# A change to a kernel

A Trainium2 kernel in raw Bass. Each change is traced through the code before it is run; then its result is given, and at the end why.

## The inputs

From the reference program:

~~~python
D_MODEL = 2048
BATCH = 1
SEQ = 256
DEPTH = 2
D_MIX = D_MODEL
RET_HEADS = 4
RET_DIM = D_MIX // 4
RET_HEAD_DIM = RET_DIM // RET_HEADS
RET_CHUNK = 128
ROPE_BASE = 10000.0
HG_HEADS = 4
HG_DIM = D_MIX // 4
HG_HEAD_DIM = HG_DIM // HG_HEADS
HG_CHUNK = 64
M_DIM = D_MIX - RET_DIM - HG_DIM
M_HEAD_DIM = 64
M_HEADS = M_DIM // M_HEAD_DIM
M_GROUPS = 2
M_STATE = 128
M_CONV = 4
M_CHUNK = 128
M_CONV_DIM = M_DIM + 2 * M_GROUPS * M_STATE
D_FF = 4 * D_MODEL
DEEPNORM_ALPHA = (2 * DEPTH) ** 0.25
DEEPNORM_BETA = (8 * DEPTH) ** -0.25
LN_EPS = 1e-5
RMS_EPS = 1e-6
N_ADA = 6
IN_SPLITS = (RET_DIM, RET_DIM, RET_DIM, RET_DIM,
             HG_DIM, HG_DIM, HG_DIM, HG_DIM,
             M_DIM, M_CONV_DIM, M_HEADS)
IN_COLS = 4 * RET_DIM + 4 * HG_DIM + M_DIM + M_CONV_DIM + M_HEADS
kernel_name = "hymba_style_ret_hgrn2_ssd_deepnorm_adaln"
_drawn_inputs = setup_inputs
def setup_inputs(seed: int = 0) -> dict:
    key = jax.random.key(seed)
    ks = jax.random.split(key, 20)
    f32 = jnp.float32
    nrm = lambda k, shp, s: jax.random.normal(k, shp, f32) * s
    dt0 = jnp.exp(jax.random.uniform(ks[12], (DEPTH, M_HEADS), f32, math.log(1e-3), math.log(1e-1)))
    return {
        "x": nrm(ks[0], (BATCH, SEQ, D_MODEL), 1.0),
        "c": nrm(ks[1], (BATCH, D_MODEL), 1.0),
        "positions": jnp.tile(jnp.arange(SEQ, dtype=jnp.int32)[None], (BATCH, 1)),
        "lb_logits": nrm(ks[2], (DEPTH, HG_DIM), 0.1),
        "w_in": nrm(ks[3], (DEPTH, D_MODEL, IN_COLS), D_MODEL ** -0.5),
        "w_out": nrm(ks[4], (DEPTH, D_MIX, D_MODEL), D_MIX ** -0.5 * DEEPNORM_BETA),
        "w_ada": nrm(ks[5], (DEPTH, D_MODEL, N_ADA * D_MODEL), 0.3 * D_MODEL ** -0.5),
        "b_ada": nrm(ks[6], (DEPTH, N_ADA * D_MODEL), 0.02),
        "ln_g": 1.0 + nrm(ks[7], (DEPTH, 2, D_MODEL), 0.02),
        "ln_b": nrm(ks[8], (DEPTH, 2, D_MODEL), 0.02),
        "hg_norm_w": 1.0 + nrm(ks[9], (DEPTH, HG_DIM), 0.02),
        "m_conv_w": nrm(ks[10], (DEPTH, M_CONV, M_CONV_DIM), M_CONV ** -0.5),
        "m_conv_b": nrm(ks[11], (DEPTH, M_CONV_DIM), 0.02),
        "m_dt_bias": dt0 + jnp.log(-jnp.expm1(-dt0)),
        "m_a_log": jnp.log(jax.random.uniform(ks[13], (DEPTH, M_HEADS), f32, 1.0, 16.0)),
        "m_d": 1.0 + nrm(ks[14], (DEPTH, M_HEADS), 0.02),
        "m_norm_w": 1.0 + nrm(ks[15], (DEPTH, M_DIM), 0.02),
        "w1": nrm(ks[16], (DEPTH, D_MODEL, D_FF), D_MODEL ** -0.5),
        "w2": nrm(ks[17], (DEPTH, D_FF, D_MODEL), D_FF ** -0.5 * DEEPNORM_BETA),
    }
def setup_inputs(seed=0):
    import zlib
    import numpy as np
    out = dict(_drawn_inputs(seed))
    spreads = {}
    factors = {'lb_logits': 5.962, 'hg_norm_w': 8.0, 'm_conv_b': 5.687, 'm_d': 8.0, 'm_norm_w': 7.327}
    for name, (base, spread) in spreads.items():
        noise = np.random.default_rng([zlib.crc32(name.encode()), seed]).standard_normal(out[name].shape)
        drawn = base * np.exp(spread * noise) if base else spread * noise
        out[name] = __import__('jax').numpy.asarray(drawn.astype(out[name].dtype))
    for name, factor in factors.items():
        out[name] = (out[name] * factor).astype(out[name].dtype)
    return out
~~~

## The kernel

This version passes the check below. Parts that the changes do not touch are left out, as marked.

~~~python
import math
from contextlib import ExitStack
import numpy as np
import concourse.bass as bass
from concourse import mybir
ALU = mybir.AluOpType
ACT = mybir.ActivationFunctionType
AX = mybir.AxisListType
F32 = mybir.dt.float32
F32R = mybir.dt.float32r
BF16 = mybir.dt.bfloat16
I32 = mybir.dt.int32
ds = bass.ds
P = 128
D = 2048
SEQ = 256
DEPTH = 2
KT = D // P
DFF = 4 * D
IN_COLS = 6672
UW = 1024
RAW_SLOTS, W_SLOTS, ADR_SLOTS = 9, 6, 3
# ... lines 23 to 30 stand in the diff
ADA_LAG = 5
NPASS = 25
NUNIT = NPASS * KT
FF0 = 9
TAIL, LAST_TAIL = 4, 6
H_AT = {0: 0, 1: 1, 2: 2, 4: 3, 6: 4, 8: 5, 10: 6, 12: 7}
RES_AT = {4: (0, 0), 5: (0, 1), 7: (1, 0), 8: (1, 1), 10: (2, 0), 11: (2, 1), 14: (3, 0), 15: (3, 1)}
BY_POOL = [[], []]
GROUPS = 4
ALPHA = (2 * DEPTH) ** 0.25
# ... lines 41 to 47 stand in the diff
ADA_AT = [{}, {}]
ADA_DUE = [{due: q for q, _, due in plan} for plan in ADA_PLAN]
for plan, at_ in zip(ADA_PLAN, ADA_AT):
    for q_, n0, due in plan:
# ... lines 52 to 60 left out
K_ID, K_TRI, K_DG = 0, 128, 128 + 384
# ... lines 62 to 90 left out
def hybrid_trunk(nc, x, c, positions, lb_logits, w_in, w_out, w_ada, b_ada, ln_g, ln_b, hg_norm_w,
                 m_conv_w, m_conv_b, m_dt_bias, m_a_log, m_d, m_norm_w, w1, w2, consts, out):
    with ExitStack() as ctx:
        place = {"at": (nc.sbuf_base + 63) // 64 * 64}
        def sb(name, shape, dt=F32, at=None):
            size = int(np.prod(shape[1:])) * (2 if dt == BF16 else 4)
            if at is None:
                at = place["at"]
                place["at"] += (size + 31) // 32 * 32
            t = nc.alloc_sbuf_tensor_at(name, shape, dt, offset=at)
            return t
        base = place["at"]
        X = sb("X", [P, 2, D])
# ... lines 104 to 115 left out
        ACC = sb("ACC", [P, UW])
        K = sb("K", [P, K_KEEP])
# ... lines 118 to 123 left out
        CT = sb("CT", [P, KT])
# ... lines 125 to 129 left out
        SC = sb("SC", [P, 2, KT])
        SH = sb("SH", [P, 2, KT])
# ... lines 132 to 149 left out
        DTC = sb("DTC", [P, 2, 2, 16])
# ... lines 151 to 158 left out
        def W(name, kb, shape, dt=F32):
            return sb(name, shape, dt, at=w_at + kb * KB)
# ... lines 161 to 201 left out
        TM[3] = TM[2]
        HJ = W("HJ", 0, [P, P])
        LNG = W("LNG", 8, [P, D])
        GB = W("GB", 16, [P, D])
# ... lines 206 to 212 stand in the diff
        LMs = sb("LMs", [P, 1024], at=t2l_at + 12 * KB)
        FREQ = W("FREQ", 12, [P, 64])
        POSI = sb("POSI", [P, 2], I32, at=w_at + 13 * KB)
        POSF = W("POSF", 14, [P, 2])
# ... lines 217 to 223 left out
        PS = ctx.enter_context(nc.psum_tensor("PS", [P, 8, 512], F32))
        PB = [PS[:, i, :] for i in range(8)]
        class Signal:
            def __init__(self, name, per=0, first=0):
                self.sem = ctx.enter_context(nc.semaphore(name))
                self.per, self.first = per, first
            def at(self, layer, count):
                return self.first + layer * self.per + count
# ... lines 232 to 240 left out
        ada_sum = Signal("ada_sum", 12, 4)
        ada_cols = Signal("ada_cols", 12, 4)
# ... lines 243 to 250 left out
        hT_tx = Signal("hT_tx", 32)
# ... lines 252 to 329 left out
        pro_T = Signal("pro_T")
        pro_pt = Signal("pro_pt")
        pro_act = Signal("pro_act")
        pro_c = Signal("pro_c")
        pro_cT = Signal("pro_cT")
# ... lines 335 to 340 stand in the diff
        order = {e: Signal(f"{e}_order") for e in ("act", "dve", "pool")}
        class Order:
            def __init__(self, eng, sig):
                self.eng, self.sig, self.n = eng, sig, 0
# ... lines 345 to 358 left out
        ones = K[:, K_TRI + P:K_TRI + P + 1]
# ... lines 360 to 368 left out
        turned = [q for q, _, due in sorted(ADA_PLAN[0], key=lambda x: x[2]) if q % 12 // 2 not in (2, 5)
                  and due not in (50, 92)]
        def width(p):
            return 528 if p == 3 else UW
        def bank(p, b):
            return PB[4 * (p % 2) + b]
        def work(p, b):
            return PB[4 * (1 - p % 2) + b]
# ... lines 377 to 383 left out
            return ff_sum.at(layer, 8 * g - 4 + 2 * (a + 1))
        def is_gate(q):
            return q % 12 // 2 in (2, 5)
        def cols_at(layer, q):
# ... lines 388 to 394 stand in the diff
        def ada_arrived(a):
            return ada_in[adr_slot(a)].sem, 16 * ((a - 64) // ADR_SLOTS + 1)
        def ada_added(a):
            return 2 + len(BY_VECTOR) + a - 64 + 1
        def pro_slot(a):
            if a >= PRO_ROUNDS * PRO_SLOTS:
                i = (a - PRO_ROUNDS * PRO_SLOTS) % (PRO_SLOTS - RAW_SLOTS)
                rounds = PRO_ROUNDS + (a - PRO_ROUNDS * PRO_SLOTS) // (PRO_SLOTS - RAW_SLOTS) + 1
                return RAW2[:, i, :], raw2_in[i].sem, 16 * rounds
            i, rounds = a % PRO_SLOTS, a // PRO_SLOTS + 1
            if i < RAW_SLOTS:
# ... lines 406 to 420 stand in the diff
            before = sum(u <= n for u in BY_POOL[layer])
            if by_pool(layer, n):
                return lo_pool.sem, lo_pool.at(layer, before)
            return lo_done.sem, lo_done.at(layer, n + 1 - before)
# ... lines 425 to 430 left out
        def unit_width(n):
            return width(n // KT) if n < FF0 * KT else UW
        def bc(ap, shape):
            return ap.broadcast_to(shape)
        block = ctx.enter_context(nc.Block())
        @block.sync
        def _(sp):
            def ada_load(a):
                q, k = divmod(a, 16)
                if a >= 64 + ADR_SLOTS:
                    sp.wait_ge(ada_mac.sem, ada_added(a - ADR_SLOTS))
                row, col = ADA_SEQ[q] // 12 * D + k * P, ADA_SEQ[q] % 12 * UW
                sp.dma_start(ADR[:, adr_slot(a), :], w_ada_r[row:row + P, col:col + UW]
                             ).then_inc(ada_in[adr_slot(a)].sem, 16)
            def raw_load(layer, n, src):
                slot = raw_slot(layer, n)
                if layer == 0 and n < RAW_SLOTS:
                    sp.wait_ge(*pro_used((PRO_ROUNDS - 1) * PRO_SLOTS + n))
# ... lines 449 to 455 left out
            for a in range(64):
                if a >= PRO_SLOTS:
                    sp.wait_ge(*pro_used(pro_before(a)))
                dst, arrived, _ = pro_slot(a)
# ... lines 460 to 465 left out
                sp.dma_start(dst, src).then_inc(arrived, 16)
                for n in UNITS_AFTER.get(a, ()):
                    raw_load(0, n, w_in_r[n * P:(n + 1) * P, COL0[0]:COL0[0] + UW])
            for layer in range(DEPTH):
                for p in range(FF0):
                    for kt in range(KT):
# ... lines 472 to 476 left out
                        else:
                            src = w_out_r[ds(layer * D + OUT_ORDER[kt] * P, P), (p - 7) * UW:(p - 6) * UW]
# ... lines 479 to 481 left out
                for g in range(GROUPS):
                    for m in range(4 * KT):
                        s, kt = divmod(m, KT)
# ... lines 485 to 488 left out
                        elif s < 2:
                            src = w1_r[ds(layer * D + kt * P, P), ds(g * D + s * UW, UW)]
                        else:
                            src = w2_r[ds(layer * DFF + g * D + kt * P, P), (s - 2) * UW:(s - 1) * UW]
# ... lines 493 to 495 left out
            for i in range(8):
                r, ch = divmod(i, 4)
                sp.wait_ge(x_out.sem, i + 1)
                cols = slice(ch * 512, (ch + 1) * 512)
                sp.dma_start(out_r[:, r, cols], X[:, r, cols]).then_inc(out_done.sem, 16)
            sp.wait_ge(out_done.sem, 16 * 8)
        @block.gpsimd
        def _(pool):
            link = Order(pool, order["pool"])
            pool.memset(EPS[:, :], LN_EPS)
# ... lines 506 to 511 stand in the diff
            pool.memset(NMR[:, :], 0.0).then_inc(x_ready.sem, 6)
            pool.wait_ge(hi_done.sem, hi_done.at(0, 16))
            for dst, src in ((LMs[:, :], consts[:, K_LM:K_LM + 1024]), (MLR[:, :], consts[:, K_ML:K_LM]),
                             (K[:, K_DG:], consts[:, K_DG:K_KEEP])):
                pool.dma_start(dst, src).then_inc(pro_k.sem, 16)
            def add_y(layer, k, half):
                for b in range(4):
                    r, col = b // 2, half * UW + (b % 2) * 512
                    pool.wait_ge(gated.sem, gated.at(layer, k + b + 1))
                    xc = X[:, r, col:col + 512]
                    pool.tensor_tensor(xc, xc, Y4[:, b, :], ALU.add).then_inc(x_add.sem, 1)
# ... lines 523 to 527 left out
            def load_gate_bias(layer, s, half):
                pool.dma_start(GB[:, half * UW:(half + 1) * UW],
                               b_ada[ds(layer, 1), (2 + 3 * s) * D + half * UW:(2 + 3 * s) * D + (half + 1) * UW
                                     ].squeeze(0).partition_broadcast(P)).then_inc(gb_in[half].sem, 16)
            for layer in range(DEPTH):
                for p in range(FF0):
                    for kt in range(KT):
                        at, n = (p, kt), p * KT + kt
                        if p in (2, 3) and kt in HG_X1:
                            i = (p - 2) * 4 + HG_X1.index(kt)
                            h, t = divmod(i, 2)
# ... lines 539 to 542 left out
                            pool.tensor_tensor(E2[:, i % 2, 0:7, :], E2[:, i % 2, 0:7, :],
                                               bc(kk.unsqueeze(1), [P, 7, P]), ALU.mult).then_inc(hg_ek.sem, 1)
# ... lines 545 to 580 left out
        def _(act):
            link = Order(act, order["act"])
# ... lines 583 to 604 left out
            act.activation(E16[:, :], PB[0][:, 0:KT], ACT.Exp, scale=-1.0).then_inc(pro_act.sem, 1)
            for dst, src in loads:
                act.dma_start(dst, src, allow_slow_non_contiguous=True).then_inc(pro_in.sem, 16)
            act.wait_ge(pro_T.sem, 1)
# ... lines 609 to 614 stand in the diff
            act.activation(SIN[:, :, :], ANG[:, :, :], ACT.Sin).then_inc(pro_act.sem, 1)
            act.activation(S2[:, :, :], ANG[:, :, :], ACT.Sin, scale=0.5).then_inc(pro_act.sem, 1)
            def hi_split(layer, n):
                w, k = unit_width(n), raw_slot(layer, n)
                act.wait_ge(raw_in[k].sem, raw_landed(layer, n))
                act.wait_ge(unit_done.sem, unit_done.at(layer, n + 1) - W_SLOTS)
                act.activation(WH[:, wh_slot(layer, n), 0:w], RAW[:, k, 0:w], ACT.Copy).then_inc(hi_done.sem, 1)
            def t_out(tt_, src, k, dst, hi_sig, scale, bias):
                for j in range(2):
                    s = scale[:, j:j + 1] if scale is not None else 1.0
                    b = bias[:, j:j + 1] if bias is not None else 0.0
                    cols = src[:, j * SEQ:(j + 1) * SEQ]
                    act.activation(tt_[:, (k + j) % 4, :], cols, ACT.Identity, bias=b, scale=s)
                    act.activation(dst[:, j, :], cols, ACT.Identity, bias=b, scale=s).then_inc(hi_sig.sem, 1)
            def h_tiles(layer, s, b):
                if layer == 0 and s == 0 and b in (0, 4):
                    act.wait_ge(pro_cols.sem, 1 + b // 4)
                elif b == (6 if layer == 0 and s == 0 else 0):
                    act.wait_ge(cols_set.sem, cols_set.at(layer, s + 1))
                if b == 0:
                    act.wait_ge(xT_first.sem, xT_first.at(layer, s + 1))
                for j in range(2):
                    if b or j:
                        act.wait_ge(xT.sem, xT.at(layer, 8 * s + b + 1))
                    kt = 2 * b + j
                    cols = x_bank(layer, s, kt)[:, j * SEQ:(j + 1) * SEQ]
                    bias, scale = SH[:, s, kt:kt + 1], SC[:, s, kt:kt + 1]
                    act.activation(HTh[:, kt, :], cols, ACT.Identity, bias=bias, scale=scale).then_inc(hT_hi.sem, 1)
                    if kt >= 4:
                        act.wait_ge(hT_ready.sem, hT_ready.at(layer, 16 * s + kt - 3))
                    act.activation(TX[:, kt % 4, :], cols, ACT.Identity, bias=bias, scale=scale
                                   ).then_inc(hT_tx.sem, 1)
# ... lines 647 to 654 left out
            def rsqrt(layer, k, cols):
                act.wait_ge(rs_in.sem, rs_in.at(layer, k))
                act.activation(RA[:, 0:cols], RV[:, 0:cols], ACT.Sqrt).then_inc(rs_act.sem, 1)
            def ln_sqrt(count, r0, r1):
                act.wait_ge(rs_in.sem, count)
                act.activation(RA[:, r0:r1], MV[:, r0:r1, 1], ACT.Sqrt, bias=EPS[:, 0:1]).then_inc(rs_act.sem, 1)
            def scale_ln(layer, s):
                act.wait_ge(ln_gb_in.sem, ln_gb_in.at(layer, 32 * (s + 1)))
                act.activation(LNG[:, :], LNG[:, :], ACT.Copy, scale=ALPHA)
                act.activation(LNB[:, :], LNB[:, :], ACT.Copy, scale=ALPHA).then_inc(ln_scaled.sem, 1)
# ... lines 665 to 680 left out
            def evacuate(layer, p):
                act.wait_ge(unit_done.sem, unit_done.at(layer, KT * (p + 1)))
                halves = [(r, h) for r in range(2) for h in range(2)]
                if p == 0:
                    act.activation(QT[:, 0:2, :], bank(0, 0)[:, :], ACT.Copy)
                    act.activation(QT[:, 2:4, :], bank(0, 1)[:, :], ACT.Copy)
                    act.activation(EQ[:, 0:4, :], bank(0, 2)[:, :], ACT.Sigmoid)
                    ins = act.activation(EQ[:, 4:8, :], bank(0, 3)[:, :], ACT.Sigmoid)
                elif p in (1, 5):
                    val, gate = (V, SG) if p == 1 else (RVv, RSG)
                    for r in range(2):
                        act.activation(val[:, r, :], bank(p, 2 * r)[:, :], ACT.Copy)
                    for r in range(2):
                        ins = act.activation(gate[:, r, :], bank(p, 2 * r + 1)[:, :], ACT.Silu)
                elif p == 2:
                    for b in range(4):
                        ins = act.activation(U[:, 2 * b:2 * b + 2, :], bank(2, b)[:, :], ACT.Copy)
                elif p == 3:
                    act.activation(BU[:, 0:2, :], bank(3, 0)[:, :], ACT.Copy)
                    act.activation(BU[:, 2:4, :], bank(3, 1)[:, :], ACT.Copy)
                    ins = act.activation(DTR[:, :], bank(3, 2)[0:16, 0:SEQ], ACT.Copy)
                elif p == 4:
                    act.wait_ge(t2_ready.sem, t2_ready.at(layer, 4))
                    for r, h in halves:
                        ins = act.activation(QK[:, r, h * 512:(h + 1) * 512], bank(4, 2 * r + h)[:, :], ACT.Copy)
# ... lines 706 to 709 left out
            def conv_tap3(layer, p, src, dst, first, count):
                act.wait_ge(set_free.sem, set_free.at(layer, p + 1))
                for j in range(count):
                    t = first + j
                    act.activation(dst[:, j, :], src[:, j, :], ACT.Identity, bias=cCB[:, t:t + 1],
                                   scale=cCW[:, 3, t:t + 1]).then_inc(cv_in.sem, 1)
            def hg_out(layer, i, p):
                h, t = divmod(i, 2)
                act.wait_ge(hg_o.sem, hg_o.at(layer, i + 1))
                o = work(p, 2)[:, 0:P]
# ... lines 720 to 732 stand in the diff
                    for kt in range(KT):
                        n = p * KT + kt
                        if (W_SLOTS if layer else PRO_SPLITS) <= n + AHEAD < FF0 * KT + 2:
                            hi_split(layer, n + AHEAD)
                        at = (p, kt)
                        if layer and p == 0 and kt % 2 == 0 and kt < 14:
                            h_tiles(layer, 0, kt // 2 + 1)
                        if layer == 0 and at == (0, 10):
                            h_tiles(0, 0, 7)
                        if at == (1, 3) and layer == 0:
                            for r in range(2):
                                act.activation(X[:, r, :], X[:, r, :], ACT.Copy, scale=ALPHA)
# ... lines 745 to 751 left out
                        if at == (1, 9):
                            act.wait_ge(hg_logT.sem, hg_logT.at(layer, 1))
                            act.activation(LFh[:, 0, :], work(1, 0)[:, :], ACT.Copy)
                            act.activation(LFh[:, 1, :], work(1, 1)[:, :], ACT.Copy).then_inc(hg_log.sem, 1)
                        if p in (2, 3) and kt in HG_X1:
                            i = (p - 2) * 4 + HG_X1.index(kt)
# ... lines 758 to 764 left out
                        if (p, kt - 1) in HG_O:
                            hg_out(layer, HG_O.index((p, kt - 1)), p)
                        if p in (2, 3) and kt in HG_M and HG_M.index(kt) % 2:
# ... lines 768 to 771 left out
                            act.activation(SX[:, :], work(p, 0)[:, 0:P], ACT.Copy).then_inc(hg_sx.sem, 1)
# ... lines 773 to 800 left out
                        if at == (4, 12):
                            act.wait_ge(dt_cum.sem, dt_cum.at(layer, 1))
                            act.activation(CUMh[:, :], CUM[:, :], ACT.Copy).then_inc(cum_hi.sem, 1)
                            act.wait_ge(dt_rows.sem, dt_rows.at(layer, 1))
                            act.activation(DTC[:, :, :, :], work(4, 2)[:, 0:64], ACT.Copy).then_inc(dt_ready.sem, 1)
                        if p == 5 and kt in M_ARG:
# ... lines 807 to 812 left out
                            for e in range(2):
                                hd = 2 * i + e
                                cb = work(5, 2 + i % 2)[:, e * SEQ:(e + 1) * SEQ]
                                act.activation(MW[:, i % 2, e, 0:SEQ], cb, ACT.Relu, scale=-1.0,
                                               bias=DTC[:, 0, 1, hd:hd + 1])
                                ins = act.activation(MW[:, i % 2, e, SEQ:384], cb[:, P:SEQ], ACT.Relu, scale=-1.0,
                                                     bias=DTC[:, 1, 1, hd:hd + 1])
# ... lines 820 to 823 left out
                        if at == (6, 4):
# ... lines 825 to 828 left out
                            act.activation(RKT[:, 2:4, :], work(6, 3)[:, :], ACT.Copy).then_inc(r_Te.sem, 1)
# ... lines 830 to 849 left out
                for g in range(GROUPS):
                    def take_out(k, after, src):
# ... lines 852 to 857 left out
                        act.activation(FS[:, k % 2, :], src, ACT.Copy).then_inc(ff_out.sem, 1)
                    def square_high(k):
                        act.wait_ge(ff_sq.sem, ff_sq.at(layer, g * 8 + k + 1))
                        act.activation(T2h[:, 2 * k:2 * k + 2, :], SQ[:, k % 2, :], ACT.Copy).then_inc(ff_hi.sem, 1)
# ... lines 862 to 882 left out
        def _(dve):
            link = Order(dve, order["dve"])
            tt, ts, stt = dve.tensor_tensor, dve.tensor_scalar, dve.scalar_tensor_tensor
            def ada_mul(a):
# ... lines 887 to 889 left out
                if k == 0:
                    dve.wait_ge(ada_sum.sem, q)
# ... lines 892 to 896 left out
            def ada_out(sum_count, col, bank_ap):
                dve.wait_ge(ada_sum.sem, sum_count)
                tt(ADA[:, ds(col, 8)], bank_ap[:, 0:8], PT[:, ds(col, 8)], ALU.add).then_inc(ada_cols.sem, 1)
            def gate_out(q, p):
                layer, s, half = q // 12, q % 12 // 6, q % 2
                dve.wait_ge(ada_sum.sem, ADA_POS[q] + 1)
# ... lines 903 to 906 left out
                ins.then_inc(ada_cols.sem, 1)
            def conditioning_out(q, p, b):
                if is_gate(q):
                    gate_out(q, p)
                elif q in turned:
                    dve.wait_ge(ada_sum.sem, ADA_POS[q] + 1)
                    at = 4 * (1 - p % 2) + 2
                    dve.tensor_reduce(TOTAL[:, :], PS[:, at:at + 2, :].rearrange("p b (i k) -> p (b i) k", k=P), AX.X,
                                      ALU.add).then_inc(ada_total.sem, 1)
                    dve.wait_ge(ada_total.sem, turned.index(q) + 1)
                    tt(ADA[:, ds(q * 8, 8)], TOTAL[:, :], PT[:, ds(q * 8, 8)], ALU.add).then_inc(ada_cols.sem, 1)
# ... lines 918 to 929 left out
            def tables():
# ... lines 931 to 935 left out
                dve.wait_ge(pro_pt.sem, 1)
# ... lines 937 to 944 left out
                ts(ANG[:, :, :], ANG[:, :, :], 3.1415925, -3.1415925, ALU.min, ALU.max).then_inc(pro_dve.sem, 1)
# ... lines 946 to 967 left out
            def h_lo(layer, s, b):
                for kt in (2 * b, 2 * b + 1):
                    t_lo(TX, hT_tx, hT_tx.at(layer, 16 * s + kt + 1), kt, HTh[:, kt, :], HTl[:, kt, :], hT_ready)
# ... lines 971 to 974 left out
            def newton(count, var, eps, rr, ra):
                dve.wait_ge(rs_act.sem, count)
# ... lines 977 to 980 left out
            def rms(layer, k, cols, width_):
                ts(RV[:, 0:cols], SSQ[:, 0:cols], 1.0 / width_, RMS_EPS, ALU.mult, ALU.add).then_inc(rs_in.sem, 1)
                newton(rs_act.at(layer, k), RV[:, 0:cols], 0.0, RR[:, 0:cols], RA[:, 0:cols]).then_inc(rs_out.sem, 1)
# ... lines 984 to 988 left out
            def quarter(layer, s, i, p, k, passes):
# ... lines 990 to 998 left out
                tt(xc, xc, Y4[:, i, :], ALU.add).then_inc(x_add.sem, 1)
# ... lines 1000 to 1006 left out
            def norm(r, c0, c1):
                xc = X[:, r, c0:c1]
                ts(xc, xc, MV[:, r, 0:1], RR[:, r:r + 1], ALU.subtract, ALU.mult).then_inc(x_ready.sem, 1)
# ... lines 1010 to 1014 left out
            def layer_norm(layer, s, p, k, passes, gate, n):
                dve.wait_ge(ada_cols.sem, cols_at(layer, gate))
# ... lines 1017 to 1030 left out
            def last_layer_norm(layer, p, k, passes, gate):
# ... lines 1032 to 1037 left out
                def rest(ch):
                    xc, cols = X[:, 0, ch * 512:(ch + 1) * 512], slice(ch * 512, (ch + 1) * 512)
                    stt(xc, xc, RR[:, 0:1], LNB[:, cols], ALU.mult, ALU.add).then_inc(ln_mul.sem, 1)
                def finish(ch):
                    xc, cols = X[:, 0, ch * 512:(ch + 1) * 512], slice(ch * 512, (ch + 1) * 512)
                    dve.wait_ge(ln_mul.sem, ch + 1)
                    stt(xc, LNG[:, cols], NMR[:, 0:1], xc, ALU.mult, ALU.add).then_inc(x_out.sem, 1)
                def finish_low(ch):
                    xc = X[:, 1, ch * 512:(ch + 1) * 512]
                    dve.wait_ge(ln_w.sem, ch + 1)
                    stt(xc, xc, RR[:, 1:2], work(p, ch)[:, :], ALU.mult, ALU.add).then_inc(x_out.sem, 1)
                dve.wait_ge(ada_cols.sem, cols_at(layer, gate))
# ... lines 1050 to 1067 left out
                ts(DIAG[:, :], ident, NMR[:, 1:2], None, ALU.mult).then_inc(ln_diag.sem, 1)
# ... lines 1069 to 1077 left out
            def residual(layer, s, ch, part):
                cols = slice(ch * 512, (ch + 1) * 512)
# ... lines 1080 to 1088 left out
            def gate_y(layer, p, k, half, passes, gate):
                dve.wait_ge(unit_done.sem, passes)
                dve.wait_ge(ada_cols.sem, cols_at(layer, gate))
# ... lines 1092 to 1101 left out
            def square_sum(layer, g, k):
# ... lines 1103 to 1105 left out
                tt(y, y, PS[:, b0:b0 + 2, 0:SEQ], ALU.add).then_inc(ff_sum.sem, 1)
# ... lines 1107 to 1112 left out
            def sub_layer_cols(layer, s):
                a0, li = layer * 96 + 48 * s, 2 * layer + s - 1
                dve.wait_ge(ada_cols.sem, cols_at(layer, 3 + 6 * s))
                sc, sh, shift = SC[:, s, :], SH[:, s, :], ADA[:, ds(a0, 16)]
                link(ts(sc, ADA[:, ds(a0 + 16, 16)], 1.0, None, ALU.add))
                link(tt(sh, sc, PT[:, T_LNB + 16 * li:T_LNB + 16 * li + 16], ALU.mult))
                tt(sh, sh, shift, ALU.add)
                tt(sc, sc, PT[:, T_LNG + 16 * li:T_LNG + 16 * li + 16], ALU.mult).then_inc(cols_set.sem, 1)
            def conv(layer, src, dst, j, t, last):
                dve.wait_ge(cv_in.sem, cv_in.at(layer, t + 1))
                for tap in (2, 1, 0):
                    sh = 3 - tap
                    ins = stt(dst[:, j, sh:SEQ], src[:, j, 0:SEQ - sh], cCW[:, tap, t:t + 1], dst[:, j, sh:SEQ],
                              ALU.mult, ALU.add)
                    if tap:
                        link(ins)
                if last:
                    ins.then_inc(cv_done.sem, 1)
            def hg_mask(layer, i, p):
# ... lines 1132 to 1139 left out
                link(tt(MS[:, 0:4, :], MS[:, 0:4, :], MS[:, 4:8, :], ALU.add))
                link(tt(MS[:, 0:2, :], MS[:, 0:2, :], MS[:, 2:4, :], ALU.add))
                tt(SM[:, :], MS[:, 0, :], MS[:, 1, :], ALU.add).then_inc(hg_sm.sem, 1)
            def first_mul(a):
# ... lines 1144 to 1153 stand in the diff
                ins.then_inc(ada_mac.sem, 1)
            def first_muls(blocks):
                for a in blocks:
                    if a in BY_VECTOR:
# ... lines 1158 to 1170 stand in the diff
                dve.tensor_copy(SH[:, 0, t0:t1], ADA[:, t0:t1]).then_inc((cols_set if g == 3 else pro_cols).sem, 1)
# ... lines 1172 to 1213 stand in the diff
            lo_split(0, 13)
            h_lo(0, 0, 6)
            for layer in range(DEPTH):
                for p in range(FF0):
                    for kt in range(KT):
                        n = p * KT + kt
                        at = (p, kt)
                        if p in (2, 3) and kt in HG_M:
                            hg_mask(layer, (p - 2) * 4 + HG_M.index(kt), p)
                        if (layer or n + AHEAD >= PRO_SPLITS) and n + AHEAD < FF0 * KT + 2:
                            lo_split(layer, n + AHEAD)
                        if layer and p == 0 and kt % 2 == 0 and kt < 14:
                            h_lo(layer, 0, kt // 2 + 1)
                        if layer == 0 and at == (0, 10):
                            h_lo(0, 0, 7)
# ... lines 1229 to 1238 left out
                        if at == (1, 3):
                            dve.wait_ge(set_free.sem, set_free.at(layer, 1))
                            for h in range(4):
                                fh = EQ[:, 2 * h:2 * h + 2, :]
                                ts(fh, fh, cOML[:, h:h + 1], cLB[:, h:h + 1], ALU.mult, ALU.add
                                   ).then_inc(hg_f.sem, 1)
                            dve.wait_ge(hg_f.sem, hg_f.at(layer, 4))
                            ts(KTt[:, :, :], EQ[:, :, :], -1.0, 1.0, ALU.mult, ALU.add).then_inc(hg_k.sem, 1)
# ... lines 1247 to 1271 left out
                        if at == (4, 5):
                            dve.wait_ge(dt_exp.sem, dt_exp.at(layer, 1))
                            ts(DTW[2][:, :], DTW[1][:, :], 1.0, None, ALU.add).then_inc(dt_u.sem, 1)
# ... lines 1275 to 1283 left out
                        if at == (4, 7):
# ... lines 1285 to 1291 left out
                            dve.tensor_tensor_scan(CUM[:, :], bc(ones[0:16, :], [16, SEQ]), DTW[0][:, :], 0.0,
                                                   ALU.mult, ALU.add).then_inc(dt_cum.sem, 1)
# ... lines 1294 to 1316 left out
                        if at in ((5, 3), (5, 11)):
# ... lines 1318 to 1320 left out
                            a1 = RA1[:, :].rearrange("p (h f) -> p h f", f=64)
# ... lines 1322 to 1325 left out
                            tt(b1, qk, bc(SIN[:, r, :].unsqueeze(1), [P, 16, 64]), ALU.mult).then_inc(r_prod.sem, 1)
                        if at in ((5, 4), (5, 14)):
# ... lines 1328 to 1333 left out
                            tt(qh[:, :, 1, :], bh[:, :, 0, :], ah[:, :, 1, :], ALU.add).then_inc(r_rot.sem, 1)
                        if p == 5 and kt in M_MUL:
# ... lines 1336 to 1339 left out
                            tt(MW[:, i % 2, :, :], MW[:, i % 2, :, :],
                               bc(SB[:, i // 4, :].unsqueeze(1), [P, 2, 384]), ALU.mult).then_inc(m_m.sem, 1)
# ... lines 1342 to 1356 left out
                        if at == (6, 9):
# ... lines 1358 to 1360 left out
                            for i in range(8):
                                cols = slice((i % 4) * P, (i % 4 + 1) * P)
# ... lines 1363 to 1429 left out
        def _(pe):
            mm, tr = pe.matmul, pe.transpose
            def ada_sums(mac_count, bank_ap):
                pe.wait_ge(ada_mac.sem, mac_count)
                for i in range(8):
                    ins = mm(bank_ap[:, i:i + 1], ACC[:, i * P:(i + 1) * P], ones, start=True, stop=True)
                ins.then_inc(ada_sum.sem, 1)
            def gate_sums(mac_count, p):
                pe.wait_ge(ada_mac.sem, mac_count)
                for h in range(2):
                    ins = mm(work(p, 2 + h)[:, :], ones_all, ACC[:, h * 512:(h + 1) * 512], start=True, stop=True)
                ins.then_inc(ada_sum.sem, 1)
            def conditioning_sums(q, p, b):
                if is_gate(q):
                    gate_sums(ada_added(16 * ADA_POS[q] + 15), p)
                elif q in turned:
                    pe.wait_ge(ada_mac.sem, ada_added(16 * ADA_POS[q] + 15))
                    for i in range(8):
                        ins = tr(work(p, 2 + i // 4)[:, i % 4 * P:(i % 4 + 1) * P], ACC[:, i * P:(i + 1) * P], ident)
                    ins.then_inc(ada_sum.sem, 1)
# ... lines 1450 to 1452 left out
            tr(PB[0][:, 0:KT], CS[:, :], ident[0:KT, 0:KT]).then_inc(pro_cT.sem, 1)
            pe.wait_ge(pro_st.sem, 16 * 10)
            for j, rows in enumerate((P, P, 104, 96)):
                at = min(j * P, T_LNG)
                ins = tr(PB[1][:, at:at + rows], ST[0:rows, j, :], ident[0:rows, 0:rows])
# ... lines 1458 to 1465 stand in the diff
                for j in range(2):
                    for r in range(2):
                        kt = 2 * b + j
                        ins = tr(x_bank(layer, s, kt)[:, j * SEQ + r * P:j * SEQ + (r + 1) * P],
                                 X[:, r, kt * P:(kt + 1) * P], ident)
                    if b == 0 and j == 0:
                        ins.then_inc(xT_first.sem, 1)
                ins.then_inc(xT.sem, 1)
            def first_unit(layer, s, n, p, kt, first, last):
                pe.wait_ge(*lo_ready(layer, n))
                slot = (wh_slot(layer, n), raw_slot(layer, n))
                for i, (a, w) in enumerate(((HTh, WH), (HTh, WL), (HTl, WH))):
# ... lines 1478 to 1481 left out
                    for j in range(8):
                        dst = bank(p, j // 2)[:, (j % 2) * SEQ:(j % 2 + 1) * SEQ]
                        ins = mm(dst, w[:, slot[w is WL], j * P:(j + 1) * P], a[:, kt, :],
                                 start=first and i == 0 and j % 2 == 0, stop=last and i == 2, skip_group_check=True)
                ins.then_inc(unit_done.sem, 1)
            def last_units(layer, s, units, p, tiles):
                for q in range(4):
                    r, h = divmod(q, 2)
                    rows = slice(r * P, (r + 1) * P)
                    for n, kt in zip(units, tiles):
# ... lines 1492 to 1494 left out
                        for i, (a, w) in enumerate(((T2h, WH), (T2h, WL), (T2l, WH))):
                            ins = mm(bank(p, q)[:, :], a[:, kt, rows], w[:, slot[w is WL], h * 512:(h + 1) * 512],
# ... lines 1497 to 1501 left out
            def unit(layer, n, m, p, kt, left, kind, first, last):
# ... lines 1503 to 1512 left out
                else:
                    tiles = 4 if kind == "bc" else 8
                    for j in range(tiles):
                        dst = bank(p, j // 2)[:, (j % 2) * SEQ:(j % 2 + 1) * SEQ]
                        cols = slice(j * P, (j + 1) * P)
# ... lines 1518 to 1525 left out
            def split_columns(layer, n, p, i):
                pe.wait_ge(*lo_ready(layer, n))
                wh, wl = wh_slot(layer, n), raw_slot(layer, n)
                for t in range(2):
                    kt = 2 * i + t
                    for j in range(4):
                        cols = slice(t * 512 + j * P, t * 512 + (j + 1) * P)
                        mm(bank(p, j)[:, :], WH[:, wh, cols], HT[:, kt, :, :], start=kt == 0, stop=False,
                           skip_group_check=True)
# ... lines 1535 to 1537 left out
            def hg_levels(layer, i, p):
# ... lines 1539 to 1548 left out
                for lo, hi, m in ((0, 384, 512), (384, 512, (7 + t) * P)):
                    for part, f in enumerate((LFh, LFl)):
                        f = f[:, t, h * P:(h + 1) * P]
                        ins = mm(work(p, 1)[:, lo:hi], f, MLR[:, m:m + hi - lo], start=part == 0, stop=part == 1)
                ins.then_inc(hg_x.sem, 1)
            def hg_scores(layer, i, p):
                h, t = divmod(i, 2)
                rows = slice(t * P, (t + 1) * P)
# ... lines 1557 to 1559 left out
                for lv in range(7):
                    mm(work(p, 2 + lv // 4)[:, (lv % 4) * P:(lv % 4 + 1) * P], E2[:, i % 2, lv, :], EQ2[:, i % 2, lv, :],
                       start=True, stop=True)
                if t == 1:
                    if i in HG_EARLY:
                        pe.wait_ge(hg_e.sem, hg_e.at(layer, i + 2))
                    mm(work(p, 0)[:, 0:P], CROSSK[:, :], EQ2[:, i % 2, 7, :], start=True, stop=True)
                mm(work(p, 3)[:, 384:512], KTt[:, h, rows], QT[:, h, rows], start=True, stop=True
                   ).then_inc(hg_s.sem, 1)
            def hg_output(layer, i, p):
                h, t = divmod(i, 2)
                cols = slice(h * P, (h + 1) * P)
                pe.wait_ge(hg_sm.sem, hg_sm.at(layer, i + 1))
                o = work(p, 2)[:, 0:P]
                ins = mm(o, SM[:, :], V[:, t, cols], start=True, stop=(t == 0))
                if t == 1:
                    pe.wait_ge(hg_sx.sem, hg_sx.at(layer, (i + 1) // 2))
                    ins = mm(o, SX[:, :], V[:, 0, cols], start=False, stop=True)
                ins.then_inc(hg_o.sem, 1)
            def rows_to_t2(src, bank_of, n):
                for j in range(n):
                    for r in range(2):
# ... lines 1582 to 1643 stand in the diff
                    kind = "bc" if p == 3 else "cols" if p in (0, 2) else "rows"
                    if p == 1:
                        pe.wait_ge(hT_tx.sem, hT_tx.at(layer, 16))
                    if p >= 2:
# ... lines 1648 to 1663 left out
                    for kt in range(KT):
                        n = p * KT + kt
                        at = (p, kt)
                        if n - 3 in ADA_DUE[layer]:
                            pe.wait_ge(ada_cols.sem, ADA_POS[ADA_DUE[layer][n - 3]] + 1)
                        if layer == 0 and n < PRO_UNITS:
                            continue
                        if layer and p == 0 and kt in H_AT:
                            x_transpose(layer, 0, H_AT[kt])
# ... lines 1673 to 1810 left out
                for g in range(GROUPS):
                    for m in range(4 * KT):
                        s, kt = divmod(m, KT)
                        p = ff_pass(g, m)
                        if m == 0:
                            if g == 0:
                                pe.wait_ge(ada_cols.sem, cols_at(layer, 5))
# ... lines 1818 to 1820 left out
                        if m == 16 and g == 0:
                            pe.wait_ge(gated.sem, gated.at(layer, 8))
                            pe.wait_ge(hT_tx.sem, hT_tx.at(layer, 32))
# ... lines 1824 to 1854 left out
                        if n - 3 in ADA_DUE[layer]:
                            pe.wait_ge(ada_cols.sem, ADA_POS[ADA_DUE[layer][n - 3]] + 1)
# ... lines 1857 to 1880 left out
~~~

## The check

Each version is built for the chip and then run in the instruction-level simulator with its race detector on. The run must end, and the outputs must be finite and agree with the reference within bounds. A version can fail by a data race, a semaphore race, a deadlock, NaN or inf, wrong values, a read of memory that it has not written, or a refusal by the build. The simulator fills memory that was never written with NaN and refuses most reads of bytes that still belong to an earlier tile.

## Change 1, to the kernel above

~~~diff
--- before.py
+++ after.py
@@ -23,8 +23,8 @@
 PRO_SLOTS = 16
 PRO_ROUNDS = 3
 PRO_UNITS, PRO_SPLITS = 11, 14
-BY_TENSOR = [a for a in range(64) if (a < 48 and a % 16 in (3, 6, 9, 12, 15)) or a in (51, 55, 59, 63)]
-BY_VECTOR = [a for a in range(64) if a not in BY_TENSOR]
+BATCHES = [(0, 4), (6, 10), (16, 20), (22, 26), (32, 36), (38, 42), (48, 52), (53, 57), (58, 62)]
+BY_VECTOR = [a for a in range(64) if not any(a0 <= a < a1 for a0, a1 in BATCHES)]
 UNITS_AFTER = {39: (0,), 41: (1,), 43: (2,), 45: (3,), 49: (4,), 51: (5,), 53: (6,), 55: (7,), 57: (8,), 59: (9,),
                61: (10,), 63: (11,)}
 AHEAD = 4
@@ -41,7 +41,7 @@
 LN_EPS, RMS_EPS = 1e-5, 1e-6
 ADA_SEQ = [0, 1, 2, 3, 6, 7, 8, 9, 4, 5, 10, 11, 12, 13, 14, 15, 18, 19, 20, 21, 16, 17, 22, 23]
 ADA_POS = {q: s for s, q in enumerate(ADA_SEQ)}
-ADA_PLAN = [[(6, 12, 28), (7, 29, 50), (8, 75, 92), (9, 93, 106), (4, 107, 125), (5, 126, 140),
+ADA_PLAN = [[(6, 7, 20), (7, 21, 34), (8, 35, 50), (9, 75, 92), (4, 93, 106), (5, 107, 134),
              (10, 144, 172), (11, 173, 195), (12, 196, 220), (13, 221, 248), (14, 249, 266),
              (15, 267, 292), (18, 293, 315), (19, 316, 340), (20, 341, 364), (21, 365, 392)],
             [(16, 80, 106), (17, 107, 134), (22, 144, 172), (23, 173, 195)]]
@@ -206,7 +206,9 @@
         LNB = W("LNB", 24, [P, D])
         Y4 = W("Y4", 0, [P, 4, 512])
         FS, SQ = Y4[:, 0:2, :], Y4[:, 2:4, :]
-        PACC = [ACC, W("ACC2", 24, [P, UW])]
+        PACC = [ACC, W("ACC3", 28, [P, UW])]
+        ROWS = W("ROWS", 24, [P, UW])
+        FOUR = sb("FOUR", [P, 1])
         RAW2 = sb("RAW2", [P, PRO_SLOTS - RAW_SLOTS, UW], at=t2h_at)
         ST = W("ST", 0, [P, 4, P])
         CS = W("CS", 3, [KT, P])
@@ -335,6 +337,7 @@
         pro_k = Signal("pro_k")
         pro_lm = Signal("pro_lm")
         pro_pe = Signal("pro_pe")
+        pro_rows = Signal("pro_rows")
         pro_cols = Signal("pro_cols")
         pro_dve = Signal("pro_dve")
         out_done = Signal("out_done")
@@ -388,7 +391,7 @@
             return ADA_POS[12 * layer + q] + 1
         def x_bank(layer, s, kt):
             if layer == 0 and s == 0:
-                return work(0, kt // 2 % 3)
+                return work(0, kt // 2 % 2)
             return work(s * FF0, 3 if kt == 1 else kt // 2 % 4)
         def adr_slot(a):
             return (a - 64) % ADR_SLOTS
@@ -406,15 +409,16 @@
                 return RAW[:, i, :], raw_in[i].sem, 16 * rounds
             return RAW2[:, i - RAW_SLOTS, :], raw2_in[i - RAW_SLOTS].sem, 16 * rounds
         def pro_used(a):
-            if a in BY_TENSOR:
-                return pro_pe.sem, BY_TENSOR.index(a) + 1
+            for i, (a0, a1) in enumerate(BATCHES):
+                if a0 <= a < a1:
+                    return pro_pe.sem, i + 1
             return ada_mac.sem, 2 + BY_VECTOR.index(a) + 1
         def pro_before(a):
             if a >= PRO_ROUNDS * PRO_SLOTS:
                 return a - (PRO_SLOTS - RAW_SLOTS)
             return a - PRO_SLOTS
-        def pro_bank(g):
-            return (PB[3], PB[2], PB[7], PB[7])[g]
+        def pro_bank(g, h):
+            return PB[(0, 2, 6, 6)[g] + h]
         def by_pool(layer, n):
             return n in BY_POOL[layer]
         def lo_ready(layer, n):
@@ -506,6 +510,9 @@
             pool.memset(RV[:, :], 1.0)
             pool.memset(RR[:, :], 1.0).then_inc(unit_done.sem, W_SLOTS)
             pool.memset(IDLE[:, :], 0.0)
+            link(pool.memset(FOUR[:, :], 0.0))
+            for j in range(4):
+                link(pool.memset(FOUR[32 * j:32 * j + 1, :], 1.0))
             pool.memset(SSQ[:, :], 1.0).then_inc(ada_mac.sem, 2)
             pool.dma_start(X[:, :, :], x_r).then_inc(pro_x.sem, 16)
             pool.wait_ge(pro_x.sem, 16)
@@ -609,6 +616,14 @@
             act.activation(PT[:, :], PB[1][:, 0:456], ACT.Copy).then_inc(pro_pt.sem, 1)
             act.wait_ge(pro_in.sem, 16 * 6)
             act.activation(AL[:, :], AL[:, :], ACT.Exp).then_inc(pro_act.sem, 1)
+            def first_rows(g):
+                act.wait_ge(pro_pe.sem, sum(a0 < 16 * g + 16 for a0, _ in BATCHES))
+                if g:
+                    act.wait_ge(ada_sum.sem, g)
+                for h in range(2):
+                    ins = act.activation(ROWS[:, h * 512:(h + 1) * 512], pro_bank(g, h)[:, :], ACT.Copy)
+                ins.then_inc(pro_rows.sem, 1)
+            first_rows(0)
             act.wait_ge(pro_dve.sem, 1)
             act.activation(LX[:, :], LX[:, :], ACT.Exp).then_inc(pro_act.sem, 1)
             act.wait_ge(pro_dve.sem, 2)
@@ -720,13 +735,20 @@
                 act.activation(LF[:, t, h * P:(h + 1) * P], o, ACT.Copy)
                 act.activation(HJ[:, :], o, ACT.Square, accum_out=SSQ[:, t * 4 + h:t * 4 + h + 1]
                                ).then_inc(hg_oe.sem, 1)
+            first_rows(1)
             act.activation(ACT_IDLE[:, :], PT[:, 0:1], ACT.Identity)
-            for b in range(4):
+            for b in range(3):
                 h_tiles(0, 0, b)
-            for n in range(PRO_SPLITS):
+            hi_split(0, 0)
+            h_tiles(0, 0, 3)
+            hi_split(0, 1)
+            first_rows(2)
+            for n in range(2, PRO_SPLITS):
                 hi_split(0, n)
-                if n in (6, 7):
-                    h_tiles(0, 0, n - 2)
+                if n in (5, 7):
+                    h_tiles(0, 0, (n + 3) // 2)
+                if n == 10:
+                    first_rows(3)
             h_tiles(0, 0, 6)
             for layer in range(DEPTH):
                 for p in range(FF0):
@@ -1144,10 +1166,10 @@
                 block_, arrived, count = pro_slot(a)
                 acc, k = PACC[a // 16 % 2], a % 16
                 dve.wait_ge(arrived, count)
-                if k == 0:
+                if k == 4:
                     if a >= 32:
                         dve.wait_ge(ada_sum.sem, a // 16 - 1)
-                    ins = ts(acc[:, :], block_, CT[:, 0:1], None, ALU.mult)
+                    ins = ts(acc[:, :], block_, CT[:, k:k + 1], None, ALU.mult)
                 else:
                     dve.wait_ge(ada_mac.sem, 2 + BY_VECTOR.index(a))
                     ins = stt(acc[:, :], block_, CT[:, k:k + 1], acc[:, :], ALU.mult, ALU.add)
@@ -1158,13 +1180,13 @@
                         first_mul(a)
             def first_out(g):
                 if g < 2:
-                    ada_out(g + 1, 16 * g, pro_bank(g))
+                    ada_out(g + 1, 16 * g, pro_bank(g, 0))
                     return
                 dve.wait_ge(ada_sum.sem, g + 1)
                 c0 = 8 + 4 * (g - 2)
                 both = slice(c0, c0 + 32)
                 out, bias = (x[:, both].rearrange("p (t n) -> p t n", t=2)[:, :, 0:4] for x in (ADA, PT))
-                tt(out, pro_bank(g)[:, 0:8].rearrange("p (t n) -> p t n", t=2), bias, ALU.add).then_inc(ada_cols.sem, 1)
+                tt(out, pro_bank(g, 0)[:, 0:8].rearrange("p (t n) -> p t n", t=2), bias, ALU.add).then_inc(ada_cols.sem, 1)
             def first_cols(g, t0, t1):
                 dve.wait_ge(ada_cols.sem, g + 1)
                 ts(SC[:, 0, t0:t1], ADA[:, 16 + t0:16 + t1], 1.0, None, ALU.add)
@@ -1172,42 +1194,39 @@
             first_muls(range(0, 16))
             dve.wait_ge(pro_pt.sem, 1)
             tables()
-            first_muls(range(16, 24))
+            first_muls(range(16, 22))
             first_out(0)
             tables_end()
             layer_cols(0)
-            first_muls(range(24, 36))
+            first_muls(range(22, 32))
             first_out(1)
             first_cols(1, 0, 8)
-            first_muls(range(36, 39))
             h_lo(0, 0, 0)
-            first_muls(range(39, 40))
+            first_muls(range(32, 38))
             h_lo(0, 0, 1)
-            first_muls(range(40, 42))
+            h_lo(0, 0, 2)
             lo_split(0, 0)
-            h_lo(0, 0, 2)
-            first_muls(range(42, 43))
+            first_muls(range(38, 43))
+            h_lo(0, 0, 3)
             lo_split(0, 1)
-            h_lo(0, 0, 3)
-            first_muls(range(43, 45))
+            first_muls(range(43, 44))
             lo_split(0, 2)
-            first_muls(range(45, 46))
+            first_muls(range(44, 46))
             lo_split(0, 3)
-            first_muls(range(46, 50))
+            first_muls(range(46, 48))
             lo_split(0, 4)
             first_out(2)
             first_cols(2, 8, 12)
-            first_muls(range(50, 52))
+            first_muls(range(48, 53))
             lo_split(0, 5)
-            first_muls(range(52, 54))
             lo_split(0, 6)
             h_lo(0, 0, 4)
-            first_muls(range(54, 56))
             lo_split(0, 7)
+            first_muls(range(53, 58))
             h_lo(0, 0, 5)
             for n in range(8, 12):
-                first_muls(range(40 + 2 * n, 42 + 2 * n))
                 lo_split(0, n)
+            first_muls(range(58, 64))
             lo_split(0, 12)
             first_out(3)
             first_cols(3, 12, 16)
@@ -1458,8 +1477,8 @@
             ins.then_inc(pro_T.sem, 1)
             def x_transpose(layer, s, b):
                 if layer == 0 and s == 0:
-                    if b >= 3:
-                        pe.wait_ge(hT_tx.sem, hT_tx.at(0, 2 * (b - 3) + 2))
+                    if b >= 2:
+                        pe.wait_ge(hT_tx.sem, hT_tx.at(0, 2 * (b - 2) + 2))
                 elif b >= 3:
                     pe.wait_ge(hT_tx.sem, hT_tx.at(layer, 16 * s + 2 * max(b - 4, 0) + 2))
                 pe.wait_ge(x_ready.sem, x_ready.at(layer, 6 * s + (2 if b == 0 else 4 if b < 4 else 6)) - 6)
@@ -1582,62 +1601,62 @@
                         ins = tr(bank_of(j // 2)[:, (j % 2) * SEQ + r * P:(j % 2) * SEQ + (r + 1) * P],
                                  src[:, r, j * P:(j + 1) * P], ident)
                 ins.then_inc(t2_T.sem, 1)
-            def first_block(a):
-                g, k = divmod(a, 16)
-                block_, arrived, count = pro_slot(a)
-                pe.wait_ge(arrived, count)
-                for i in range(8):
-                    ins = mm(pro_bank(g)[:, i:i + 1], block_[:, i * P:(i + 1) * P], CT[:, k:k + 1],
-                             start=a % 16 == 3 and i == 0, stop=False, skip_group_check=True)
+            def first_batch(i):
+                a0, a1 = BATCHES[i]
+                g = a0 // 16
+                for a in range(a0, a1):
+                    pe.wait_ge(*pro_slot(a)[1:])
+                for h in range(2):
+                    for j, a in enumerate(range(a0, a1)):
+                        ins = mm(pro_bank(g, h)[32 * j:32 * j + 32, :], bc(CT[:, a % 16:a % 16 + 1], [P, 32]),
+                                 pro_slot(a)[0][:, h * 512:(h + 1) * 512], start=a % 16 < 4,
+                                 stop=i + 1 == len(BATCHES) or BATCHES[i + 1][0] // 16 > g)
                 ins.then_inc(pro_pe.sem, 1)
             def first_sums(g):
-                pe.wait_ge(*pro_used(BY_VECTOR[-1] if g == 3 else 16 * g + 14))
+                pe.wait_ge(pro_rows.sem, g + 1)
+                pe.wait_ge(*pro_used(16 * g + 15))
                 for i in range(8):
-                    ins = mm(pro_bank(g)[:, i:i + 1], PACC[g % 2][:, i * P:(i + 1) * P], ones, start=False,
-                             stop=True, skip_group_check=True)
+                    cols = slice(i * P, (i + 1) * P)
+                    mm(pro_bank(g, 0)[:, i:i + 1], ROWS[:, cols], FOUR[:, :], start=True, stop=False)
+                    ins = mm(pro_bank(g, 0)[:, i:i + 1], PACC[g % 2][:, cols], ones, start=False, stop=True)
                 ins.then_inc(ada_sum.sem, 1)
             def early_unit(n):
                 first_unit(0, 0, n, 0, n, n == 0, False)
             pe.wait_ge(pro_in.sem, 16 * 6)
             pe.wait_ge(*pro_used(BY_VECTOR[0]))
-            for a in (3, 6, 9):
-                first_block(a)
-            for b in range(3):
+            first_batch(0)
+            first_batch(1)
+            for b in range(2):
                 x_transpose(0, 0, b)
-            first_block(12)
-            first_block(15)
             first_sums(0)
-            for a in (19, 22, 25, 28, 31):
-                first_block(a)
+            first_batch(2)
+            first_batch(3)
             first_sums(1)
-            first_block(35)
-            first_block(38)
+            first_batch(4)
             pe.wait_ge(ada_cols.sem, 2)
+            x_transpose(0, 0, 2)
             x_transpose(0, 0, 3)
+            first_batch(5)
             early_unit(0)
-            first_block(41)
+            early_unit(1)
             x_transpose(0, 0, 4)
-            early_unit(1)
-            first_block(44)
+            early_unit(2)
             x_transpose(0, 0, 5)
-            early_unit(2)
-            x_transpose(0, 0, 6)
             early_unit(3)
-            first_block(47)
             first_sums(2)
             early_unit(4)
             pe.wait_ge(ada_cols.sem, 3)
-            first_block(51)
+            first_batch(6)
             early_unit(5)
             early_unit(6)
-            first_block(55)
+            x_transpose(0, 0, 6)
+            first_batch(7)
             early_unit(7)
+            early_unit(8)
             x_transpose(0, 0, 7)
-            early_unit(8)
-            first_block(59)
             early_unit(9)
+            first_batch(8)
             early_unit(10)
-            first_block(63)
             first_sums(3)
             for layer in range(DEPTH):
                 for p in range(FF0):
~~~

### Trace

1. Hunks in order.
 - `BATCHES` (nine groups of four) replaces `BY_TENSOR`; `BY_VECTOR` becomes its complement.
 - `ADA_PLAN[0]` moves due points.
 - `PACC[1]` moves to W at 28 KB; new `ROWS` at 24 KB, `FOUR` [P,1], `pro_rows`.
 - `x_bank` uses two banks, work(0,0..1).
 - `pro_used` and `pro_bank(g,h)` change.
 - Pool writes `FOUR`.
 - ACT gains `first_rows`, and its splits are reordered.
 - DVE `first_mul` starts at k == 4; `first_out` and the prologue order change.
 - PE gets `first_batch`, a new `first_sums` and a new order.

2. Sets. The batches cover 0-3, 6-9, 16-19, 22-25, 32-35, 38-41, 48-51, 53-56, 58-61. `BY_VECTOR` is 4,5,10-15 (8), 20,21,26-31 (8), 36,37,42-47 (8), 52,57,62,63 (4): 28 in all. Does k == 4 open each group? Groups 0-2 start at 4, 20, 36, and group 3 at 52, 52 % 16 = 4. Yes. `ada_added` uses `2 + len(BY_VECTOR)`, so it follows.

3. Batch matmul shapes. `pro_bank(g, h)[32*j:32*j+32, :]` has M = 32 and N = 512, with K = 128 and a stationary [P,32] broadcast of a CT column. j = 0..3 gives column tiles 0, 32, 64, 96, which the Trainium skill's TensorE page allows. One bank holds 512 fp32. The zero region is bank × quadrant, so each j clears only its own quadrant. `start=a % 16 < 4`: group 0 first batch 0-3, group 1 16-19, group 2 32-35, group 3 48-51. All four start. Then 6-9 (k = 6..9), 53-56 (5..8), 58-61 accumulate on the same quadrant j. Stop: the last batch of each group. i=1: BATCHES[2][0]//16 = 1 > 0. Good. A stride-0 stationary read is legal as an access pattern; the dtype of CT and slots is fp32 as before.

4. Is the four-row sum right? Each quadrant holds 32 identical rows of partial sums. `ROWS` copies all 128 rows; `FOUR` is 1 at partitions 0, 32, 64, 96. `mm(..., ROWS[:, cols], FOUR)` gives out[m] = sum of four rows, then `PACC` × ones adds the vector part. Column i: start=True clears the bank's bits in all quadrants, but column i then accumulates at once with start=False while its bit is set, and earlier columns are finished. Data stay. Values are right.

5. Banks. pro_bank: g=0 gives PB0, PB1; g=1 PB2, PB3; g=2 and g=3 PB6, PB7. Prologue PB0 also held the E16 source (`PB[0][:, 0:KT]`) and PB1 the PT transposes. `work(0,b)` is PB[4+b], so x_bank uses PB4, PB5; PB6/PB7 are free of x now. `bank(0,b)` is PB0..3 for unit 0. Does batch 0 overwrite PB0/PB1 before ACT reads them? PE waits `pro_in >= 96` and `pro_used(4)` = ada_mac ≥ 3. `pro_in` increments come after the E16 read in ACT's queue: the Exp, then `act.dma_start` from ACT. Queue issue alone is not completion of the Exp read, yet `first_mul(4)` needs CT, built from E16, so ada_mac ≥ 3 implies the E16 read finished. That covers PB0. For PB1: the read is `act.activation(PT[:, :], PB[1][:, 0:456], ACT.Copy).then_inc(pro_pt.sem, 1)`, after pro_T and the left-out ACT lines.

6. Is PB1's reuse ordered behind that read? Before the change, first_block(3) wrote PB[3] for group 0 and x used work banks, so PB1 was first written by early_unit(0), after `ada_cols >= 2`, which depends on PT. Now `first_batch(0)` with h=1 writes `PB[1]`, once past PE's own transposes, after only: `pro_in >= 96`, ada_mac ≥ 3 and block arrivals. Does any of these follow the PT copy? On DVE, `first_muls(range(0, 16))` precedes `dve.wait_ge(pro_pt.sem, 1)`, so ada_mac 3 (block 4) can be reached with pro_pt still 0. `pro_in` counts DMAs issued by ACT in `for dst, src in loads`, before `act.wait_ge(pro_T.sem, 1)`, which precedes the PT copy. Whether all six come from that loop is not printed, but ACT itself runs `act.wait_ge(pro_in.sem, 16 * 6)` after the PT copy, consistent with them.

7. Could a slot's arrival order it? Batch 0 reads blocks 0-3, loaded by sync with no wait, as a < PRO_SLOTS. Batch 1 reads 6-9, likewise. PE's earlier statements: `tr(PB[0]...)`, `pro_st` wait, four transposes into PB1, `ins.then_inc(pro_T.sem, 1)`. PE's own queue orders its transposes before the batch, not ACT's read. `x_transpose` has no part before the batch. The lines after `pro_T` and before the batch are printed in part: `def x_transpose`, partly left-out defs, `def early_unit`, then the two waits. Left out inside are bodies of defs.

8. Does the `pro_in` wait transitively hold the PT copy? A DMA issued by ACT before the wait on pro_T cannot. If some of the six were issued by other engines, those are not printed either as depending on pro_pt. The printed loop places them before. The left-out lines 583-604 sit before the Exp, so earlier than the PT copy. Lines 609-614 as shown begin with the PT copy, immediately after the `act.wait_ge(pro_T.sem, 1)`; no load lies between.

9. Consequence. ACT waits pro_T, then reads PB1 columns 0..455 across partitions. PE, as soon as blocks 0-3 are in and ada_mac ≥ 3, writes PB1 quadrants 0-3, columns 0..511. Nothing orders these. Is ada_mac ≥ 3 late enough in practice? It needs block 4's arrival and CT, which itself needs E16 and pro_cT; a `pro_st` wait of ten DMAs precedes the transposes. Timing may separate them, but the race detector asks for ordering. Does CT's chain include ACT work after the PT copy? `E16` Exp precedes it (pro_act 1); the CT producer on DVE is left out; pro_act 2 comes from `AL` Exp, after the PT copy, which CT has no evident reason to await. The signal `pro_c` covers CS loading. No printed line supplies the order.

10. Other places.
 - FOUR: pool `link` orders each memset; the final `SSQ` memset increments ada_mac by 2, following a linked wait. The last link precedes it, so if link waits, FOUR is complete before first_sums. Starts 0, 32, 64, 96 are legal.
 - `ROWS` at 24-28 KB and `ACC3` at 28-32 KB overlay `LNB` (24, [P,D] = 8 KB); old ACC2 overlaid it too, and LNB loads come late on unprinted lines. W slots 0-5 at 4 KB each would end at 24 KB if these are the overlay; the layout is not printed.
 - `first_rows(0)`: counts starts < 16, 2 batches; pro_pe ≥ 2. g=3: 9. `first_rows(1)` waits ada_sum ≥ 1, so ROWS is free. g=2 waits ada_sum ≥ 2; g=3 ≥ 3.

11. Deadlock walk. ACT first_rows(0) waits only on PE batches 0-1, then releases tables through later Exp. DVE does 0-15, then `tables()`, which waits pro_pt; first_sums(0) needs ada_mac for 15 and pro_rows 1. Closed. first_rows(1) needs batches 2-3, blocks to 25, whose slots reuse 0-9, released by pro_pe 1-2 and vector 4,5. Then first_cols(1) → h_tiles b=0..2; b=2 needs x_transpose 2, after batch 4 and ada_cols 2. first_rows(2) needs batch 5 (38-41), behind x_transpose 3, which waits hT_tx 4, from h_tiles b=1. h_tiles(3) precedes it. hi_split(0,0) waits raw unit 0, issued after block 39. Block 39 reuses slot 7's block 23, batch 3. Closed. early_unit(1) needs lo_split(0,1) and first_muls(38-43); x_transpose(4) waits hT_tx 6. h_tiles(4) at n=5 needs pro_cols from first_out(2), after first_rows(2). first_sums(2) follows early_unit(3), whose hi_split 3 comes before n=5. Closed.

12. PB6 for g=3: batch 6 follows `pe.wait_ge(ada_cols.sem, 3)`, so DVE has read g=2. PB2/PB3 for early_unit(0) follow ada_cols 2. PB0's first_sums(0) waits pro_rows 1, after the ACT copy. Each of these reuses carries an explicit wait, unlike PB1 in step 6.

13. Weighing: the one reuse without a printed closing wait is batch 0's write of PB1 against ACT's PT copy, a cross-engine write after read. CT's unprinted producer could conceivably wait further, which leaves some doubt. The forecast is a data race on PB1; if some unseen line orders it, the rest traces clean.

Verdict before the run: it fails with a data race (chance of passing: 42 in 100).

### Result

The version failed with a data race.

~~~text
PsumBankConflict: PSUM bank conflict (core 0): PE WRITE(PS) and the earlier Activation READ(PS) both use PSUM bank 1, partitions 0-31, and nothing orders them: the earlier instruction is Activation instruction #20 and engine PE is only synchronized with Activation instructions through #13.
Prior Instruction I-2785 : ACT Activation wait:S[pro_T]>=1 out=[dt.float32@PT_64_set:[[456, 128], [1, 456]]] in=[dt.float32@PS_set+512:[[4096, 128], [1, 456]], 0, 1, 0] func=ActivationFunctionType.Copy  update:S[pro_pt]++1
Current Instruction I-10851 :  PE Matmult out=[dt.float32@PS_set+512:[[4096, 32], [1, 512]]] in=[dt.float32@RAW_54_set+512:[[9216, 128], [1, 512]], dt.float32@CT_66_set:[[16, 128], [0, 32]]] start_tensor_calc=True stop_tensor_calc=False tile_size=(128, 32) tile_position=(0, 0) 
~~~

## Trying a fix

Steps 5, 6 and 9 found it: Activation instruction #20, waiting on `pro_T`, reads PSUM bank 1 into `PT` and increments `pro_pt`; the PE Matmult of `first_batch(0)`, h=1, is synchronized only through #13. PE needs a `pro_pt` wait before that batch.

~~~diff
--- before.py
+++ after.py
@@ -1625,4 +1625,5 @@
             pe.wait_ge(pro_in.sem, 16 * 6)
             pe.wait_ge(*pro_used(BY_VECTOR[0]))
+            pe.wait_ge(pro_pt.sem, 1)
             first_batch(0)
             first_batch(1)
~~~

`pro_pt` rises when the PT copy completes, so every batch write to PB[1] follows it. That copy needs only `pro_T`, which PE has already given, and nothing from the batches, so no cycle appears; `pro_pt` also has no other printed increment. The remaining risk is a fault that the early stop hid, most likely around the earlier due points 20 and 34, whose bank waits are not printed. That leaves a pass more likely than not. Chance of passing: 77 in 100.

The patched version passed the check.

The run confirms that a PE wait for `pro_pt` before `first_batch(0)` closes the reported conflict, and that the simulator finds no other fault once the wait is there; the patched version was not run on a chip. It cures the fault: the increment belongs to the copy itself. It gives up any overlap of batches 0 and 1, their `PB[0]` half included, with the PT copy. The risk named around due points 20 and 34 was a guess at left-out waits.

## Why change 1 failed

The unchanged kernel was protected by its `pro_bank`, `(PB[3], PB[2], PB[7], PB[7])`: after its own transposes PE next wrote PB1 in `early_unit(0)`, after `pe.wait_ge(ada_cols.sem, 2)`, which DVE reaches only past `pro_pt`.

The deciding rule stands in the Trainium skill's PSUM page: TensorE and ScalarE must be ordered per bank and quadrant. On a chip (not run) an overlap raises `PSUM_COLLISION` and corrupts the read; an earlier matmul overwrites the table.

The trace in hindsight. Steps 6 to 9 decided it, and they hold. Recounted: `BY_VECTOR` holds 8 + 8 + 8 + 4 = 28; 16 × 6 = 96; `x_transpose` 3 and 4 wait for `hT_tx` 4 and 6.

Step 9 rested on the left-out producer of `CT`, and step 8 partly on the left-out list `loads` of the `pro_in` DMAs; the message settles both, since PE was not synchronized with the copy. Step 10's place for the W slots was a guess. Step 11 names `first_muls(38-43)`, one block too far: the call before `lo_split(0, 1)` is `first_muls(range(38, 43))`, whose only vector block is 42, and block 43 comes after the split. Step 13 calls PB1 the one reuse without a printed closing wait, but step 5's order for PB0 rests on the left-out producer of `CT` as well. The patched version keeps the batches, `ROWS` and `FOUR`, so its pass bears out steps 3 and 4, and the other conclusions of steps 10 and 11, for the simulator.

To carry over. When a change makes PE write a PSUM bank earlier or for a new purpose, list the last reads and writes of that bank's quadrants by ACT and DVE, and check that some wait PE makes before its first write there follows the completion of each. A wait on another chain, such as `ada_mac` here, can be met before that access completes.
